# A change to a kernel

A Trainium2 kernel in Tile. Each change is traced through the code before it is run; then its result is given, and at the end why.

## The inputs

From the reference program:

~~~python
D_MODEL = 1024
BATCH = 1
SEQ = 1024
DEPTH = 1
HEAD_DIM = 64
HEADS_PER_GROUP = 4
DILATED_GROUPS = ((128, 1), (512, 4), (2048, 16))
N_ATTN_GROUPS = len(DILATED_GROUPS)
N_ATTN_HEADS = N_ATTN_GROUPS * HEADS_PER_GROUP
ATTN_WIDTH = N_ATTN_HEADS * HEAD_DIM
ATTN_OUT_WIDTH = HEADS_PER_GROUP * HEAD_DIM
BLOCK = 128
N_BUCKETS = 32
MAX_DISTANCE = 2048
NEG_INF = -1e30
SSM_GROUP = 16
SSM_WIDTH = 512
SSM_GROUPS = SSM_WIDTH // SSM_GROUP
SSM_STATE = 64
DT_MIN = 1e-3
DT_MAX = 1e-1
D_FF = 2816
EPS = 1e-6
IN_WIDTH = 3 * ATTN_WIDTH + SSM_WIDTH + 2 * D_MODEL
kernel_name = "hybrid_dilated_attn_s5_macaron"
~~~

The reference program's inputs, by name, type and shape:

~~~text
x: float32 [1, 1024, 1024]
ffn1_norm: float32 [1, 1024]
ffn1_w_gate: float32 [1, 1024, 2816]
ffn1_w_up: float32 [1, 1024, 2816]
ffn1_w_down: float32 [1, 2816, 1024]
mix_norm: float32 [1, 1024]
w_in: float32 [1, 1024, 4864]
gate_bias: float32 [1, 2048]
rel_bias_table: float32 [32, 12]
ssm_a_re: float32 [1, 32, 64]
ssm_a_im: float32 [1, 32, 64]
ssm_log_dt: float32 [1, 32]
ssm_b_re: float32 [1, 32, 64, 16]
ssm_b_im: float32 [1, 32, 64, 16]
ssm_c_re: float32 [1, 32, 16, 64]
ssm_c_im: float32 [1, 32, 16, 64]
ssm_d: float32 [1, 512]
ssm_w_glu: float32 [1, 512, 1024]
w_attn_branch: float32 [1, 256, 1024]
w_ssm_branch: float32 [1, 512, 1024]
w_out: float32 [1, 1024, 1024]
ffn2_norm: float32 [1, 1024]
ffn2_w_gate: float32 [1, 1024, 2816]
ffn2_w_up: float32 [1, 1024, 2816]
ffn2_w_down: float32 [1, 2816, 1024]
final_norm: float32 [1024]
~~~

## The kernel

This version passes the check below. Parts that the changes do not touch are left out, as marked.

~~~python
import math
from contextlib import ExitStack
import numpy as np
import concourse.bass as bass
import concourse.tile as tile
from concourse import mybir
from concourse._compat import with_exitstack
F32 = mybir.dt.float32
F32R = mybir.dt.float32r
I32 = mybir.dt.int32
AF = mybir.ActivationFunctionType
OP = mybir.AluOpType
AX = mybir.AxisListType
S = 1024
D = 1024
KD = 8
NT = 8
FF = 2816
NF = FF // 128
EPS = 1e-6
NEG = -1e30
DIL = (1, 4, 16)
NB, MAXD = 32, 2048
def _bucket(dist):
    if dist < NB // 2:
        return dist
    v = np.log(np.float32(dist) / np.float32(NB // 2)) / np.float32(math.log(MAXD / (NB // 2)))
    return min(NB // 2 + int(np.float32(v) * np.float32(NB - NB // 2)), NB - 1)
class _Recorder:
    def __init__(self, engine, ops):
        self._engine, self._ops = engine, ops
    def __getattr__(self, name):
        f = getattr(self._engine, name)
        return lambda *a, **k: self._ops.append(lambda: f(*a, **k))
@with_exitstack
def tile_layer(ctx: ExitStack, tc: tile.TileContext, w, out: bass.AP, taps=None):
    nc = tc.nc
    ctx.enter_context(tc.manual_schedule())
    consts = ctx.enter_context(tc.tile_pool(name="consts", bufs=1))
    sb = ctx.enter_context(tc.tile_pool(name="sb", bufs=1))
    ps = ctx.enter_context(tc.tile_pool(name="ps", bufs=1, space=bass.MemoryType.PSUM))
    dram = ctx.enter_context(tc.tile_pool(name="dram", bufs=1, space=bass.MemoryType.DRAM))
    V, A, G, P = nc.vector, nc.scalar, nc.gpsimd, nc.tensor
    def bank(i):
        return ps.tile([128, 512], F32, name=f"bank{i}", tag=f"bank{i}")
    def slot(name, dt=F32):
        return sb.tile([128, 1024], dt, name=name, tag="g", bufs=41)
    def half_slot(name):
        return sb.tile([128, 512], F32, name=name, tag="h", bufs=15)
    def two(name):
        t = slot(name)
        return t[:, :512], t[:, 512:]
    def dt_(shape, name):
        return dram.tile(list(shape), F32, name=name)
    def split(hi, lo, src, scale=None, e=None):
        if scale is None:
            A.copy(out=hi, in_=src)
            (e or V).tensor_tensor(out=lo, in0=src, in1=hi.bitcast(F32), op=OP.subtract)
        else:
            A.activation(out=hi, in_=src, func=AF.Copy, scale=scale)
            V.scalar_tensor_tensor(lo, src, scale, hi.bitcast(F32), op0=OP.mult, op1=OP.subtract)
    pid = half_slot("pid")[:, :128]
    G.iota(pid, pattern=[[1, 128]], base=0, channel_multiplier=-1, allow_small_or_imprecise_dtypes=True)
    ident = consts.tile([128, 128], F32, name="ident")
    V.tensor_scalar(ident, pid, 0.0, None, op0=OP.is_equal)
    gains = consts.tile([128, 3, KD], F32, name="gains")
    gbias = consts.tile([128, 16], F32, name="gbias")
# ... lines 68 to 70 left out
    def load_to(n):
        while st["load"] < min(n, len(loads)):
            raws[st["load"]] = loads[st["load"]]()
            st["load"] += 1
    def pump(to):
        to = min(to, len(makes))
        while st["make"] < to:
            while st["pre"] < min(st["make"] + st["pre_ahead"], len(makes)):
                need, pre = makes[st["pre"]][:2]
                load_to(need)
# ... lines 81 to 84 left out
            st["make"] += 1
            nx = makes[min(st["make"], len(makes) - 1)]
            load_to(nx[0] + min(st["rb"], nx[3]))
    def next_unit(ahead=None):
        n = st["use"]
        st["use"] += 1
        pump(n + 1 + (st["ahead"] if ahead is None else ahead))
        return units.pop(n)
    def pair(name):
        t = slot(name, F32R)
        return t[:, :512], t[:, 512:]
    def plain(dma):
        i = len(loads)
        def load():
            r = slot("wraw")
            dma(r)
            return r
        def make():
            hi, lo = slot("whi", F32R), slot("wlo", F32R)
            split(hi, lo, raws.pop(i), None, G)
            return hi, lo
        loads.append(load)
        makes.append((i + 1, None, make, 9))
    def small(src):
        i = len(loads)
        def load():
            r = half_slot("araw")
            nc.sync.dma_start(out=r, in_=src)
            return r
        def make():
            p = pair("ap")
            split(p[0], p[1], raws.pop(i))
            return p
        loads.append(load)
        makes.append((i + 1, None, make, 9))
    def cols(ap, c0, n=128):
        k = ap.shape[0] // 128
        src = ap.rearrange("(k p) c -> p k c", p=128)[:, :, c0:c0 + n]
        plain(lambda r: nc.sync.dma_start(out=r.rearrange("p (k c) -> p k c", k=k), in_=src))
    def mm3(pt, lhs, rhs, start, stop, more=False):
        P.matmul(pt, lhsT=lhs[0], rhs=rhs[0], start=start, stop=False, skip_group_check=more)
        P.matmul(pt, lhsT=lhs[0], rhs=rhs[1], start=False, stop=False, skip_group_check=more)
        P.matmul(pt, lhsT=lhs[1], rhs=rhs[0], start=False, stop=stop, skip_group_check=more)
    HALF = (slice(0, 512), slice(512, 1024))
    def proj(pt, u, rhs, off=0, step=128, k0=0, k1=None):
        n = len(rhs)
        for k in range(k0, n if k1 is None else k1):
            kk = slice(off + step * k, off + step * k + 128)
            mm3(pt, (u[0][:, kk], u[1][:, kk]), rhs[k], k == 0, k == n - 1)
    X, XN, SS = {}, {}, {}
    def squares(t, cs, i, dve=False):
        if t not in XN:
            if t % 4 == 0:
                SS[t // 4] = sb.tile([128, 5, 4], F32, name="ss", tag="ss", bufs=2)
            XN[t] = slot("xn")
        o, x, acc = XN[t][:, cs], X[t][:, cs], SS[t // 4][:, i, t % 4:t % 4 + 1]
        if dve:
            V.tensor_tensor_reduce(o, x, x, 1.0, 0.0, OP.mult, OP.add, acc)
        else:
            A.activation(out=o, in_=x, func=AF.Square, accum_out=acc)
        if i == 3:
            G.tensor_scalar(acc, acc, 1.0 / D, EPS, op0=OP.mult, op1=OP.add)
    def rstd(t, E):
        y, r, m, p, z = (SS[t // 4][:, i, t % 4:t % 4 + 1] for i in range(5))
        E.tensor_scalar(y, y, 1.0 / D, p, op0=OP.mult, op1=OP.add)
        E.tensor_scalar(z, y, -0.5, None, op0=OP.mult)
        E.tensor_scalar(r.bitcast(I32), y.bitcast(I32), -0.5, float(0x5F3759DF), op0=OP.mult, op1=OP.add)
        for _ in range(3):
            E.tensor_scalar(m, r, r, z, op0=OP.mult, op1=OP.mult)
            E.tensor_scalar(r, m, 1.5, r, op0=OP.add, op1=OP.mult)
    pend = []
    def settle(left=0):
        while len(pend) > left:
            pend.pop(0)()
    def norm_to(t):
        h, i = divmod(t, 4)
        V.tensor_scalar(XN[t], X[t], SS[h][:, 1, i:i + 1], None, op0=OP.mult)
    def rstd_first(h, i0, i1, E):
        y, r, m, _, z = (SS[h][:, i, i0:i1] for i in range(5))
        E.tensor_scalar(y, y, 1.0 / D, EPS, op0=OP.mult, op1=OP.add)
        E.tensor_scalar(z, y, -0.5, None, op0=OP.mult)
        E.tensor_scalar(r.bitcast(I32), y.bitcast(I32), -0.5, float(0x5F3759DF), op0=OP.mult, op1=OP.add)
# ... lines 167 to 174 left out
    def norm_act(t):
        h, i = divmod(t, 4)
        A.activation(out=XN[t], in_=X[t], func=AF.Copy, scale=SS[h][:, 1, i:i + 1])
    def turned(h, k, b):
        pt = bank(b)
        for i in range(4):
            P.transpose(pt[:, i * 128:(i + 1) * 128], XN[4 * h + i][:, k * 128:(k + 1) * 128], ident)
        return pt
    def h_seven(h, gi, banks, H, pts=None):
        def put(name, k, f, e=None):
            p = pair(name)
            split(p[0], p[1], f, None, e)
            H[name][k] = p
        if h == 0:
            settle()
            H.update({n: [None] * 4 for n in ("b11", "b21", "b22", "T1", "T2", "T3", "T4")})
            for k in range(KD):
                n = ("b11", "b21")[k // 4]
                pt = pts[k] if pts else turned(h, k, banks[k % len(banks)])
                H[n][k % 4] = hi, lo = pair(n)
                A.activation(out=hi, in_=pt, func=AF.Copy, scale=gains[:, gi, k:k + 1])
                V.scalar_tensor_tensor(lo, pt, gains[:, gi, k:k + 1], hi.bitcast(F32), op0=OP.mult, op1=OP.subtract)
                if k % 2:
                    yield
            for i in range(4):
                del XN[i]
            return
        t2 = [slot("t2") for _ in range(2)]
        T2 = [t2[k // 2][:, HALF[k % 2]] for k in range(4)]
        F = {}
        def tt(e, o, a, b, op=OP.subtract):
            e.tensor_tensor(out=o, in0=a, in1=b, op=op)
        def whole(n, k):
            hi, lo = H[n][k]
            tt(G, F[n, k], hi.bitcast(F32), lo.bitcast(F32), OP.add)
        def block(n, k, kd):
            pt = turned(h, kd, banks[(2 * k + kd // 4) % len(banks)])
            A.activation(out=F[n, k], in_=pt, func=AF.Copy, scale=gains[:, gi, kd:kd + 1])
        for k in range(4):
            F["b11", k], F["b12", k] = two("F1")
            whole("b11", k)
        yield
        for k in range(4):
            F["b21", k], F["b22", k] = two("F2")
            whole("b21", k)
        yield
        settle()
        for k in range(5):
            if k < 4:
                block("b12", k, k)
                block("b22", k, 4 + k)
                tt(G, F["b11", k], F["b12", k], F["b11", k])
                if k == 3:
                    for i in range(4, 8):
                        del XN[i]
            if 0 < k < 5:
                tt(V, T2[k - 1], F["b22", k - 1], F["b11", k - 1])
                put("T2", k - 1, T2[k - 1])
                tt(V, F["b12", k - 1], F["b22", k - 1], F["b12", k - 1])
            if k < 4:
                yield
        H["go"] = True
        yield
        for k in range(4):
            put("T1", k, F["b11", k])
            put("T3", k, F["b12", k])
            del F["b11", k], F["b12", k]
            tt(G, F["b21", k], F["b21", k], T2[k])
        yield
        del t2, T2
        for i in range(2):
            for k in (2 * i, 2 * i + 1):
                put("b22", k, F["b22", k])
                put("T4", k, F["b21", k], G)
                del F["b22", k], F["b21", k]
            yield
    HEADS = 4
    FIRST = ("a11", "a12", "S2")
    SEVEN = ("a11", "S2", "a12", "S1", "S3", "S4", "a22")
    def seven(ap, c0):
        c = {}
        def load(d2):
            def f():
                r = slot("wraw").rearrange("p (k c) -> p k c", k=4)
                src = ap[512 * d2:512 * d2 + 512, c0:c0 + 256].rearrange("(k p) c -> p k c", p=128)
                nc.sync.dma_start(out=r, in_=src)
                c[f"a1{d2 + 1}"], c[f"a2{d2 + 1}"] = r[:, :, :128], r[:, :, 128:]
                return None
            return f
        def comb(name, a, b, op, into=None):
            def f():
                o = c[into] if into else half_slot(name).rearrange("p (k c) -> p k c", k=4)
                G.tensor_tensor(out=o, in0=c[a], in1=c[b], op=op)
                c[name] = o
            return f
        pre = {"S2": (comb("S1", "a21", "a22", OP.add), comb("S2", "S1", "a11", OP.subtract)),
               "S3": (comb("S3", "a11", "a21", OP.subtract, "a21"),),
               "S4": (comb("S4", "a12", "S2", OP.subtract, "S2"),)}
        def make(name):
            def f():
                p = pair("wp")
                pv = [x.rearrange("p (k c) -> p k c", k=4) for x in p]
                split(pv[0], pv[1], c[name])
                if name == "S1":
                    del c["S1"]
                return p
            return f
        return load(0), load(1), {n: ((lambda fs=pre[n]: [f() for f in fs]) if n in pre else None, make(n))
                                  for n in SEVEN}
    def seven_units(ms):
        i, us = len(loads), ms[:HEADS]
        for d in range(2):
            loads.extend(m[d] for m in us)
        for x, n in enumerate(FIRST):
            makes.extend((i + (j + 1 if x == 0 else len(us) + j + 1),) + m[2][n] + (min(x, 1) * 0,)
                         for j, m in enumerate(us))
        i = len(loads)
        for j, m in enumerate(us):
            makes.extend((i,) + m[2][n] + (max(0, 2 * j - 2),) for n in SEVEN if n not in FIRST)
        for m in ms[HEADS:]:
            i = len(loads)
            loads.extend(m[:2])
            makes.extend((i + (1 if n == "a11" else 2),) + m[2][n] + (9,) for n in SEVEN)
    aD = dt_((NF // 2, 7, 128, 512), "aD")
    def ffn_units(i):
        g, u, d = (w[f"ffn{i}_w_{n}"][0] for n in ("gate", "up", "down"))
        ms = [seven(x, 256 * c) for c in range(NF // 2) for x in (g, u)]
        seven_units(ms)
        down_units(d, NF // 2, lambda n, c: small(aD[c, n]))
    MID = "in the middle of a product"
    def product(pt, a, b, new):
        for k in range(4):
            kk = slice(128 * k, 128 * k + 128)
            mm3(pt, (a[0][:, kk], a[1][:, kk]), b[k], new and k == 0, k == 3, not new)
            if k == 1:
                yield MID
    class Stores(list):
        def extend(self, items):
            list.extend(self, [(2, o, t, None) for o, t in items])
        def add(self, o, t, then=None):
            self.append((2, o, t, then))
        def step(self):
            new = [(n - 1, *r) for n, *r in self]
            self[:] = [x for x in new if x[0] > 0]
            for n, o, t, then in new:
                if n <= 0:
                    nc.sync.dma_start(out=o, in_=t)
                    if then:
                        then()
        def flush(self):
            while self:
                self.step()
    def sevens(H, second_half, n, banks, head_banks, spare, emit, each, scale=lambda m: None, freed=None):
        head = {}
        def keep(m, pt):
            s1 = half_slot("s1")
            if scale(m) is None:
                A.copy(out=s1, in_=pt)
            else:
                A.activation(out=s1, in_=pt, func=AF.Copy, scale=scale(m))
            return s1
        def plus(m, o, pt, t):
            if scale(m) is None:
                V.tensor_tensor(out=o, in0=pt, in1=t, op=OP.add)
            else:
                V.scalar_tensor_tensor(o, pt, scale(m), t, op0=OP.mult, op1=OP.add)
        def first(ms):
            for m in ms:
                pa = bank(head_banks[m])
                yield from product(pa, next_unit(), H["b11"], True)
                head[m] = (pa, keep(m, pa))
                next(second_half, None)
                yield
            for m in ms:
                yield from product(head[m][0], next_unit(), H["b21"], False)
                next(second_half, None)
                yield
            while "go" not in H:
                next(second_half)
                yield
            for m in ms:
                px = bank(spare[m])
                yield from product(px, next_unit(), H["T2"], True)
                plus(m, head[m][1], px, head[m][1])
                next(second_half, None)
                yield
        def used(m, name):
            if freed is not None and m == n - 1:
                del H[name]
                freed.append(name)
        def matrix(m):
            b0, b1, b2 = banks(m)
            if m in head:
                pa, s1 = head.pop(m)
                emit(m, (0, 0), pa, None)
            else:
                pa = bank(b0)
                yield from product(pa, next_unit(), H["b11"], True)
                used(m, "b11")
                s1 = keep(m, pa)
                yield
                px = bank(b1)
                yield from product(px, next_unit(), H["T2"], True)
                used(m, "T2")
                plus(m, s1, px, s1)
                yield
                yield from product(pa, next_unit(), H["b21"], False)
                used(m, "b21")
                emit(m, (0, 0), pa, None)
                yield
            py = bank(b2)
            yield from product(py, next_unit(), H["T1"], True)
            used(m, "T1")
            s2 = half_slot("s2")
            plus(m, s2, py, s1)
            yield
            pz = bank(b1)
            yield from product(pz, next_unit(), H["T3"], True)
            used(m, "T3")
            emit(m, (1, 1), pz, s2)
            yield
            yield from product(py, next_unit(), H["b22"], False)
            used(m, "b22")
            emit(m, (0, 1), py, s1)
            yield
            yield from product(pz, next_unit(), H["T4"], False)
            used(m, "T4")
            emit(m, (1, 0), pz, s1)
            yield
# ... lines 404 to 410 left out
    def gate_up(H, second_half):
        SG, late, AB, slow = {}, Stores(), {}, []
        def emit(m, blk, pt, sbf):
            c, up = divmod(m, 2)
            if not up:
                t = half_slot("sg")
                if sbf is None:
                    A.activation(out=t, in_=pt, func=AF.Silu)
                else:
                    V.tensor_tensor(out=t, in0=pt, in1=sbf, op=OP.add)
                    A.activation(out=t, in_=t, func=AF.Silu)
                SG[blk] = t
            else:
# ... lines 424 to 435 left out
            def tt(o, a, b, op):
                def f():
                    if o == "S1":
                        ab["S1"], ab["S2"] = two("S12")
                    elif o not in ab:
                        ab[o] = half_slot(o)
                    G.tensor_tensor(out=ab[o], in0=ab[a], in1=ab[b], op=op)
                    store(o)
                return f
            def store(*names):
                late.extend((aD[c, LEFT.index(n)], ab[n]) for n in names)
# ... lines 447 to 449 left out
        def each():
            if slow:
                slow.pop(0)()
            late.step()
# ... lines 454 to 457 left out
    LEFT = ((0, 0), (1, 0), "S2", "S1", "S4", (0, 1), (1, 1))
    def down_units(d, n, left):
        ev, od, t1 = {}, {}, {}
        def load(x, c, r):
            def f():
                x[c] = slot("wraw")
                nc.sync.dma_start(out=x[c], in_=d[128 * r:128 * r + 128, :])
            return f
        def tt(o, a, b, op):
            return lambda: G.tensor_tensor(out=o(), in0=a(), in1=b(), op=op)
        def t1_(c):
            def f():
                t1[c] = half_slot("T1")
                G.tensor_tensor(out=t1[c], in0=od[c][:, HALF[1]], in1=ev[c][:, HALF[0]], op=OP.subtract)
            return f
        for m in range(7):
            for c in range(n):
                def e(i, c=c):
                    return lambda: ev[c][:, HALF[i]]
                def o(i, c=c):
                    return lambda: od[c][:, HALF[i]]
# ... lines 479 to 484 left out
                def make(raw=raw):
                    p = pair("wp")
                    split(p[0], p[1], raw())
                    return p
                makes.append((len(loads), pre, make, 9))
                left(m, c)
    def down(n, src, scale, before, after, flag=None, tail=4):
        U1, U2, U4 = [{} for _ in range(3)]
        pts, late = {}, min(4, n - 1)
        def load_x_(h):
            for t in range(4 * h, 4 * h + 4):
                X[t] = slot("x")
                nc.sync.dma_start(out=X[t], in_=src(t))
        def onto(t, hh, v):
            V.scalar_tensor_tensor(X[t][:, HALF[hh]], v, scale, X[t][:, HALF[hh]], op0=OP.mult, op1=OP.add)
        def prod(m, side, new, tail, fin, first=None):
            U = {}
            def acc(c, i):
                wu, a = U[c]
                if new and c == 0:
                    pts[side, i] = bank(4 * side + i)
                tt = slice(128 * i, 128 * i + 128)
                mm3(pts[side, i], (a[0][:, tt], a[1][:, tt]), wu, new and c == 0, c == n - 1, not new)
# ... lines 508 to 524 left out
        def keep1(i, pt):
            U1[i], U2[i] = two("U")
            A.copy(out=U1[i], in_=pt)
        def keep(U):
            def f(i, pt):
                if i not in U:
                    U[i], U[i + 1] = two("U")
                V.tensor_tensor(out=U[i], in0=pt, in1=U1[i], op=OP.add)
            return f
        def x0(c):
            if c == 0:
                load_x_(0)
        def mix0(c):
            if c < 4:
                onto(c, 0, pts.pop((0, c)))
                before(c, 0)
                onto(c, 1, U1.pop(c))
        def x1(c):
            if c == 0:
                load_x_(1)
            if late <= c < late + 4:
                i = c - late
                onto(4 + i, 1, U4.pop(i))
                onto(4 + i, 0, U2.pop(i))
        def end0(i, pt):
            onto(i, 1, pt)
            after(i, 1)
        def end1(i, pt):
            onto(4 + i, 0, pt)
            after(4 + i, 0)
        def x1_done(c):
            if c < 4:
                before(4 + c, 1)
# ... lines 558 to 565 left out
        yield from prod(6, 0, False, tail, end1, x1_done)
    def when(flag, gen):
        while not flag:
            yield
        yield from gen
    Ed = dt_((12, 128, 384), "Ed")
    def later(n, gen):
        for _ in range(n):
            yield
        yield from gen
    E1 = dt_((12, 384), "E1")
    def bias_tables():
        for g, d in enumerate(DIL):
            tab = consts.tile([4, NB], F32, name=f"tab{g}")
# ... lines 580 to 599 left out
    def bias_tile(g, hp):
        t = half_slot("T").rearrange("p (j k) -> p j k", j=2)
        src = bass.AP(tensor=Ed.tensor, offset=Ed.offset + (4 * g + 2 * hp) * 49152 + 127,
                      ap=[[383, 128], [49152, 2], [1, 256]])
        nc.sync.dma_start(out=t, in_=src)
        if DIL[g] == 16:
            G.memset(t[64:128, :, 128:192], NEG)
        return t
    T5 = 8
    PW = consts.tile([128, 2, 16, T5 + 1], F32, name="PW")
    AW = consts.tile([128, 2, 16, T5], F32, name="AW")
    AIS = consts.tile([128, 2, 16], F32, name="AIS")
    ARE = consts.tile([128, 16, 4], F32, name="ARE")
    AIE = consts.tile([128, 2, 16, 4], F32, name="AIE")
    BB = consts.tile([128, 2, 16, 16], F32, name="BB")
    BD = consts.tile([128, 2, 16, 2, 16], F32, name="BD")
    CT = consts.tile([128, 2, 16, 16], F32, name="CT")
    DC = consts.tile([128, 4], F32, name="DC")
    DEL = consts.tile([128, 16], F32, name="DEL")
    Kd = dt_((4, 128, 256), "Kd")
    MAGIC = 12582912.0
    def s5_base():
# ... lines 622 to 626 left out
        A.dma_start(out=raw[:, 0], in_=w["ssm_a_re"][0].rearrange("(p a) n -> p (a n)", a=2))
        A.dma_start(out=raw[:, 1], in_=w["ssm_a_im"][0].rearrange("(p a) n -> p (a n)", a=2))
        ld = sb.tile([16, 2], F32, name="ld", tag="ld")
        A.dma_start(out=ld, in_=w["ssm_log_dt"][0].rearrange("(p a) -> p a", a=2))
        A.dma_start(out=DC, in_=w["ssm_d"][0].rearrange("(u p) -> p u", p=128), allow_slow_non_contiguous=True)
# ... lines 632 to 638 left out
        pt = bank(7)
# ... lines 640 to 645 left out
        V = _Recorder(nc.vector, ops)
        ct = half_slot("ct")
        def tt(o, a, b, op):
            V.tensor_tensor(out=o, in0=a, in1=b, op=op)
        def rne(o, x, scale):
            V.tensor_scalar(o, x, scale, None, op0=OP.mult)
            V.tensor_scalar(o, o, MAGIC, None, op0=OP.add)
            V.tensor_scalar(o, o, -MAGIC, None, op0=OP.add)
        def poly(o, x, cs):
            V.tensor_scalar(o, x, cs[0], cs[1], op0=OP.mult, op1=OP.add)
            for c in cs[2:]:
                tt(o, o, x, OP.mult)
                V.tensor_scalar(o, o, c, None, op0=OP.add)
        def pow2(o, k):
            V.tensor_scalar(zi[0], k, 127.0, 8388608.0, op0=OP.add, op1=OP.mult)
            V.tensor_copy(out=o, in_=zi[0].bitcast(F32))
# ... lines 662 to 704 left out
        V.tensor_scalar(c, c, 1.0, None, op0=OP.add)
        V.tensor_copy(out=zi[1], in_=k)
        V.tensor_scalar(zi[2], zi[1], 1, None, op0=OP.bitwise_and)
        V.tensor_copy(out=b1, in_=zi[2])
        V.tensor_scalar(zi[2], zi[1], 2, None, op0=OP.bitwise_and)
        ss, sc = z[12], z[13]
        V.tensor_copy(out=ss, in_=zi[2])
        tt(sc, ss, b1, OP.add)
        V.tensor_scalar(ss, ss, -1.0, 1.0, op0=OP.mult, op1=OP.add)
        V.tensor_scalar(z[14], sc, 1.0, None, op0=OP.is_ge)
        V.tensor_scalar(sc, sc, 3.0, None, op0=OP.is_lt)
# ... lines 716 to 725 left out
        are, aim = PW[:, 0, :, 1], PW[:, 1, :, 1]
# ... lines 727 to 739 left out
        V.reciprocal(out=den, in_=den)
        tt(cr, cr, den, OP.mult)
        tt(ci, ci, den, OP.mult)
        def cmul(o, a, b, shape):
            t = ct
            n = int(np.prod(shape))
            tv = t[:, :n]
            if len(shape) == 2:
                tv = tv.rearrange("p (a b) -> p a b", b=shape[1])
            tt(tv, a[1], b[1], OP.mult)
            tt(o[0], a[0], b[0], OP.mult)
            tt(o[0], o[0], tv, OP.subtract)
            tt(tv, a[1], b[0], OP.mult)
            tt(o[1], a[0], b[1], OP.mult)
            tt(o[1], o[1], tv, OP.add)
# ... lines 755 to 762 left out
        def powers(X_, first):
            have = 1
            while have < T5:
                n = min(have, T5 - have)
                o = [X_[:, i, :, first + have:first + have + n] for i in range(2)]
                a = [X_[:, i, :, first:first + n] for i in range(2)]
                b = [X_[:, i, :, first + have - 1:first + have].to_broadcast([128, 16, n]) for i in range(2)]
                cmul(o, a, b, (16, n))
                have += n
# ... lines 772 to 784 left out
        V.tensor_copy(out=AIS[:, 1], in_=AW[:, 1, :, 0])
        V.tensor_reduce(out=DEL, in_=ident.rearrange("p (g c) -> p c g", c=16), axis=AX.X, op=OP.add)
# ... lines 787 to 807 left out
    def s5_tile(ut):
        q4 = slice(4 * ut, 4 * ut + 4)
        def v4(t):
            return t.rearrange("p (q j c) -> p q j c", q=4, j=T5)
        def bj(x):
            return x[:, q4, None, :].to_broadcast([128, 4, T5, 16])
# ... lines 814 to 816 left out
        U = slot("U").rearrange("p (g x) -> p g x", g=8)
# ... lines 818 to 821 left out
        W, CA = two("W"), slot("CA")
        CAv = [CA[:, 512 * i:512 * i + 512] for i in range(2)]
        t1 = half_slot("t1")
        def pw(i, lo):
            return PW[:, i, q4, lo:lo + T5, None].to_broadcast([128, 4, T5, 16])
        for o, X_, lo, sg in ((W, BB, 0, 1), (CAv, CT, 1, -1)):
# ... lines 828 to 834 left out
        WT = slot("WT")
# ... lines 836 to 856 left out
        V.tensor_copy(out=ks[:, 144:256], in_=pk[:, 16:128])
# ... lines 858 to 872 left out
        KT = slot("KT").rearrange("p (g x) -> p g x", g=8)
# ... lines 874 to 891 left out
        E = m12[:, 256:384].rearrange("p (i q k) -> p i q k", i=2, q=4)
        V.tensor_copy(out=E[:, :, :, 0:15], in_=Vr[:, :, :, 0:15, T5 - 1])
# ... lines 894 to 903 left out
        def bE(i):
            return E[:, i, :, 0:15, None].to_broadcast([128, 4, 15, T5])
        def bA(i):
            return AW[:, i, q4, None, :].to_broadcast([128, 4, 15, T5])
# ... lines 908 to 915 left out
        Y = slot("Y").rearrange("p (q a x) -> p q a x", q=4, a=2)
        pts = (bank(6), bank(7))
# ... lines 918 to 935 left out
    def s5_all():
        for ut in range(4):
            for _ in s5_tile(ut):
                late5.step()
                yield
        while len(saved) < 22:
            yield
        fetch(0, "vqk")
        late5.flush()
        done["s5"] = 4
    QKV, TB = {}, {}
# ... lines 947 to 949 left out
    def t_order(t, d):
        return t.rearrange("p (r i) -> p i r", r=d)
    def fetch(it, names):
        for n in names:
            QKV[it, n] = slot("qkv")
            nc.sync.dma_start(out=QKV[it, n], in_=Pd[n][it])
        if "k" in names:
            TB[it] = bias_tile(it % 3, it // 3)
    def attention():
        I, SS, PP, EX = {}, {}, {}, {}
        def nk(it, b):
            return 256 if (it % 3 == 0 and b > 0) or (it % 3 == 1 and b % 2) else 128
        def scores(it, b):
            if b == 0:
                I[it, "stt"] = sb.tile([128, 2, 2, 8], F32, name="stt", tag="stt", bufs=2)
# ... lines 965 to 969 left out
            S_ = half_slot("S").rearrange("p (j k) -> p j k", j=2)
# ... lines 971 to 977 left out
            nm = sb.tile([128, 2], F32, name="nm", tag="nm", bufs=3)
# ... lines 979 to 984 left out
        def exps(it, b):
            S_, n, stt, nm = EX.pop((it, b))
            for j in range(2):
                A.activation(out=S_[:, j, :n], in_=S_[:, j, :n], func=AF.Exp, bias=nm[:, j:j + 1],
                             accum_out=stt[:, 1, j, b:b + 1])
        def turn(it, b):
            n = nk(it, b)
            pt, S_ = bank(6), SS.pop((it, b))
            for j in range(2):
                for c in range(n // 128):
                    P.transpose(pt[:, 256 * j + 128 * c:256 * j + 128 * c + 128],
                                S_[:, j, 128 * c:128 * c + 128], ident)
            PP[it, b] = half_slot("PT").rearrange("p (j k) -> p j k", j=2)
            src = pt.rearrange("p (j k) -> p j k", j=2)
            A.copy(out=PP[it, b][:, :, :n], in_=src[:, :, :n])
# ... lines 1000 to 1016 left out
        def turn_v(it, h):
            if h == 0:
                I[it, "v"] = slot("v").rearrange("p (b c) -> p b c", b=8)
            vT, pt = QKV[it, "v"], bank(6)
            for b in range(4):
                P.transpose(pt[:, 128 * b:128 * b + 128], vT[:, 512 * h + 128 * b:512 * h + 128 * b + 128], ident)
            A.copy(out=I[it, "v"][:, 4 * h:4 * h + 4, :], in_=pt.rearrange("p (b c) -> p b c", b=4))
            if h:
                del QKV[it, "v"]
        def sums(it):
            stt, pt = I.pop((it, "stt")), bank(4)
            for i in range(2):
                P.transpose(pt[:16, 128 * i:128 * i + 128], stt[:, i].rearrange("p j b -> p (j b)"), ident)
            I[it, "s2"] = s2 = half_slot("s2")[:16, :256].rearrange("p (i x) -> p i x", i=2)
            V.tensor_copy(out=s2, in_=pt[:16, :256].rearrange("p (i x) -> p i x", i=2))
        def sums_out(it):
            s2 = I.pop((it, "s2"))
            for i in range(2):
                nc.sync.dma_start(out=Sd[it, i].rearrange("j (b x) -> (j b) x", x=128), in_=s2[:, i])
            done["stat"] += 1
        def out_(it):
            nc.sync.dma_start(out=Od[it], in_=I.pop((it, "Uo")))
            done["out"] += 1
        SP, TL, VL, TV = 10, 3, 5, 1
# ... lines 1041 to 1062 left out
    def chunked(dr, base, j, d):
        m = 128 // d
        if d == 1:
            ap = [[128, 8], [1, 128]]
        else:
            ap = [[m, 8], [S // d, d], [1, m]]
        return bass.AP(tensor=dr.tensor, offset=dr.offset + base + j * 1024, ap=ap)
    def combine(hp):
        def vw(t, d):
            return t if d == 1 else t.rearrange("p (r i) -> p i r", r=d)
        def nat(t, d):
            return t if d == 1 else t.rearrange("p (i r) -> p i r", r=d)
        c1, c2 = slot("c1")[:16], slot("c2")[:16]
        R = [c1[:, 256 * g:256 * g + 256].rearrange("p (i x) -> p i x", i=2) for g in range(3)]
        M = c1[:, 768:896]
# ... lines 1078 to 1087 left out
        V.tensor_tensor(out=nat(M, 4), in0=nat(R[0][:, 0], 4), in1=vw(R[1][:, 0], 4), op=OP.max)
        V.tensor_tensor(out=nat(M, 16), in0=nat(M, 16), in1=vw(R[2][:, 0], 16), op=OP.max)
        for g, d in enumerate(DIL):
            V.tensor_tensor(out=nat(Eg[:, g], d), in0=vw(R[g][:, 0], d), in1=nat(M, d), op=OP.subtract)
        A.activation(out=Eg, in_=Eg, func=AF.Exp)
# ... lines 1093 to 1095 left out
        V.tensor_tensor(out=nat(M, 4), in0=nat(R[0][:, 1], 4), in1=vw(R[1][:, 1], 4), op=OP.add)
        V.tensor_tensor(out=nat(M, 16), in0=nat(M, 16), in1=vw(R[2][:, 1], 16), op=OP.add)
        V.reciprocal(out=M, in_=M)
# ... lines 1099 to 1129 left out
    def att_all():
        while done["s5"] < 4:
            yield
        for _ in range(6):
            yield
        yield from attention()
    def att_sum(hp):
        while done["stat"] < 3 * hp + 3:
            yield
        yield
        yield from combine(hp)
    Gd = dt_((16, 128, 1024), "Gd")
    Pd = {n: dt_((6, 128, 1024), "Pd" + n) for n in "qkv"}
    MATS = [("u", 0), ("u", 1)] + [(n, g) for g in range(3) for n in "qkv"] + [("g", i) for i in range(8)]
    saved = set()
    def mixer_units():
        wi = w["w_in"][0]
        ms = [seven(wi, {"q": 0, "k": 768, "v": 1536, "u": 2304, "g": 2816}[n] + 256 * i) for n, i in MATS]
        seven_units(ms)
    def project(H, second_half, freed):
        tiles, late = {}, Stores()
        def emit(m, blk, pt, t):
# ... lines 1152 to 1166 left out
                def nat(x):
                    return x.rearrange("p (m j) -> p m j", j=T5)
# ... lines 1169 to 1172 left out
                def nat(x):
                    return x if d == 1 else x.rearrange("p (i r) -> p i r", r=d)
            if t is None:
                A.activation(out=dst, in_=nat(pt), func=AF.Copy, scale=0.125 if n == "q" else 1.0)
            elif n == "q":
                V.scalar_tensor_tensor(dst, nat(pt), 0.125, nat(t), op0=OP.mult, op1=OP.add)
            else:
                V.tensor_tensor(out=dst, in0=nat(pt), in1=nat(t), op=OP.add)
            if blk in ((0, 1), (1, 0)):
# ... lines 1182 to 1185 left out
                late.add(o, tiles.pop((m, j)), lambda: saved.add(key))
        yield from sevens(H, second_half, len(MATS), lambda m: ((0, 1, 2), (3, 2, 0), (4, 0, 3), (5, 3, 1))[m] if m < HEADS
                          else tuple((3 * m + i) % 4 for i in range(3)), (0, 3, 4, 5), (2, 1, 6, 7),
                          emit, late.step, lambda m: 0.125 if MATS[m][0] == "q" else None, freed)
# ... lines 1190 to 1192 left out
        def glu_unit(o):
            def f(r):
                rv = r.rearrange("p (k a c) -> p k a c", k=4, a=2)
                for a in range(2):
                    nc.sync.dma_start(out=rv[:, :, a, :], in_=gl.rearrange("(k p) c -> p k c", p=128)
                                      [:, :, 512 * a + 128 * o:512 * a + 128 * o + 128])
            return f
# ... lines 1200 to 1206 left out
    MS = {}
    def tanh_half(o, x):
        A.activation(out=o, in_=x, func=AF.Tanh, scale=0.5)
    def gated(o, pt, t):
        V.scalar_tensor_tensor(o, t, 1.0, pt, op0=OP.add, op1=OP.mult)
    ys = [[None] * 4, [None] * 4]
    def ssm_in(k):
        raw = slot("yr")
        nc.sync.dma_start(out=raw, in_=Yd[k])
        yield
        yield
        src = raw.rearrange("p (j m) -> p m j", j=T5)
        for h in range(2):
            p = ys[h][k] = pair("yp")
            pv = [x.rearrange("p (m j) -> p m j", j=T5) for x in p]
            split(pv[0], pv[1], src[:, 64 * h:64 * h + 64], None, G)
        yield
    def ssm_out():
        def gate(m):
            MS[m] = slot("gs")
            nc.sync.dma_start(out=MS[m], in_=Gd[8 + m])
        y2 = [[], []]
        for o in range(4):
            u = next_unit()
            if o > 1:
                gate(o - 2)
# ... lines 1233 to 1253 left out
        for m in range(8):
            if m % 2 == 0:
                ws = next_unit()
            tanh_half(MS[m], MS[m])
            if m < 6:
# ... lines 1259 to 1267 left out
    def out_operands(wo):
        wr = {}
        def load(k):
            def f():
                wr[k] = slot("wraw")
                nc.sync.dma_start(out=wr[k], in_=wo[128 * k:128 * k + 128, :])
            return f
        def left(k, h):
            def make():
                p = pair("ap")
                split(p[0], p[1], raw_m[k // 2].pop((k % 2, h)))
                return p
            makes.append((len(loads), None, make, 9))
        def right(k, hh):
            def make():
                p = pair("wp")
                split(p[0], p[1], wr[k][:, HALF[hh]])
                if hh:
                    del wr[k]
                return p
            makes.append((len(loads), None, make, 9))
        for k in range(KD):
            loads.append(load(k))
# ... lines 1291 to 1295 left out
    def out_product(src, before, after, flag):
        W, L, pts = {}, {}, {}
        def load_x_(h):
            for t in range(4 * h, 4 * h + 4):
                X[t] = slot("x")
                nc.sync.dma_start(out=X[t], in_=src(t))
        def acc(hh, i, k):
            if k == 0:
                pts[hh, i] = bank(4 * hh + i if flag == [] else i)
            tt = slice(128 * i, 128 * i + 128)
            mm3(pts[hh, i], (L[k][0][:, tt], L[k][1][:, tt]), W[k, hh], k == 0, k == KD - 1)
        def done_(t, hh):
            V.tensor_tensor(out=X[t][:, HALF[hh]], in0=pts.pop((hh, t % 4)), in1=X[t][:, HALF[hh]], op=OP.add)
            (after if hh else before)(t, hh)
        tail = 2
        for k in range(KD):
            if k == 1:
                load_x_(0)
            W[k, 0], W[k, 1], L[k] = next_unit(), next_unit(), next_unit()
            if k < KD - tail:
                for hh in range(2):
                    for i in range(4):
                        acc(hh, i, k)
                    yield
                del L[k]
        for i in range(4):
            for hh in range(2):
                for k in range(KD - tail, KD):
                    acc(hh, i, k)
                done_(i, hh)
            yield
        L.clear()
        flag.append(True)
        for hh in range(2):
            tail = 4 if hh else 1
            for k in range(KD):
                if hh == 0:
                    L[k] = next_unit()
                    if k == 1:
                        load_x_(1)
                if k < KD - tail:
                    for i in range(4):
                        acc(hh, i, k)
                    del W[k, hh]
                    if hh:
                        del L[k]
                    yield
            for i in range(4):
                for k in range(KD - tail, KD):
                    acc(hh, i, k)
                done_(4 + i, hh)
                if hh or i == 3:
                    yield
            for k in range(KD - tail, KD):
                del W[k, hh]
    def attn_out():
        ga = {}
        def gate(m):
            ga[m] = slot("ga")
            nc.sync.dma_start(out=ga[m], in_=Gd[m])
        gate(0)
        gate(1)
        for m in range(8):
            if m % 4 == 0:
                wa = next_unit()
            tanh_half(ga[m], ga[m])
            if m < 6:
# ... lines 1363 to 1372 left out
    def run(main, *side, often=()):
        side = list(side)
        for x in main:
            for s in list(side):
                if (x != MID or s in often) and next(s, "end") == "end":
                    side.remove(s)
        return side
    pace = [2]
    def fast(gen):
        n = 0
        while True:
            n += pace[0]
            while n >= 8:
                n -= 8
                if next(gen, "end") == "end":
                    return
            yield
    def drain(side):
        while side:
            for s in list(side):
                if next(s, "end") == "end":
                    side.remove(s)
    def tile_of(ap):
        return lambda t: ap[t]
    xin = w["x"][0].rearrange("(t p) d -> t p d", p=128)
    def load_x(h):
        for i in range(4):
            X[4 * h + i] = slot("x")
            nc.sync.dma_start(out=X[4 * h + i], in_=xin[4 * h + i])
    load_x(0)
    nc.sync.dma_start(out=gains[:, 0], in_=w["ffn1_norm"][0].rearrange("(k p) -> p k", p=128),
                      allow_slow_non_contiguous=True)
    ffn_units(1)
# ... lines 1406 to 1410 left out
    def gain_in(i, nm):
        G.dma_start(out=gains[:, i], in_=w[nm][0].rearrange("(k p) -> p k", p=128), allow_slow_non_contiguous=True)
    def other_gains():
        gain_in(1, "mix_norm")
        gain_in(2, "ffn2_norm")
        G.dma_start(out=gbias, in_=w["gate_bias"][0].rearrange("(m p) -> p m", p=128), allow_slow_non_contiguous=True)
        yield
    def sq_first(t, hh):
        squares(t, HALF[hh], 3)
    def normed(keep, norm=norm_to):
        def f(t, hh):
            squares(t, HALF[hh], 0)
            rstd(t, V if t == 7 else G)
            nc.sync.dma_start(out=keep[t], in_=X[t])
            def g():
                norm(t)
                del X[t]
            pend.append(g)
            settle(1)
        return sq_first, f
    H = {}
    ALL = slice(0, D)
    pts = [bank(k) for k in range(KD)]
    def turn_first(i):
        for k in range(KD):
            P.transpose(pts[k][:, i * 128:(i + 1) * 128], XN[i][:, k * 128:(k + 1) * 128], ident)
    squares(0, ALL, 0)
    rstd_first(0, 0, 1, V)
# ... lines 1439 to 1449 left out
    for i in range(4):
        del X[i]
    turn_first(2)
    turn_first(3)
    pump(1)
    for i, _ in enumerate(h_seven(0, 0, None, H, pts)):
        if i in (1, 3):
            pump(1 + (i + 1) // 2)
    del pts
    def late_half():
        for t in range(4, 8):
            squares(t, ALL, 0, t & 1)
        rstd_first(1, 0, 4, V)
        yield
        for t in range(4, 8):
            (norm_to, norm_act)[t % 2](t)
            del X[t]
        for _ in range(1):
            yield
        yield from h_seven(1, 0, (2, 3, 4, 5), H)
    drain(run(gate_up(H, late_half()), later(30, other_gains()), later(40, bias_tables()), later(60, s5_base())))
    H = {}
    half0 = []
    drain(run(down(NF // 2, tile_of(xin), 0.5, *normed(X1), half0),
              when(half0, later(3, h_seven(0, 1, (4, 5, 6, 7), H)))))
    st.update(ahead=2, rb=3)
    pace[0] = 10
    freed = []
    def ssm_first(k):
        while len(freed) < k + 1:
            yield
        yield from ssm_in(k)
    att = fast(att_all())
    side = run(project(H, later(0, h_seven(1, 1, (1, 2, 6, 7), H)), freed), s5_all(),
               att, att_sum(0), att_sum(1),
               *(ssm_first(k) for k in range(4)),
               often=(att,))
# ... lines 1487 to 1491 left out
    H = {}
    half0 = []
    st.update(ahead=7, pre_ahead=2)
    drain(run(out_product(tile_of(X1), *normed(X2, norm_act), half0),
              when(half0, later(9, h_seven(0, 2, (4, 5, 6, 7), H)))))
    st.update(ahead=4, rb=4, pre_ahead=2)
    drain(run(gate_up(H, later(1, h_seven(1, 2, (2, 3, 4, 5), H)))))
    fg = slot("fgain")
    A.dma_start(out=fg, in_=w["final_norm"][None, :].to_broadcast([128, D]))
    def gain_first(t, hh):
        squares(t, HALF[hh], 3)
        V.tensor_tensor(out=X[t][:, HALF[hh]], in0=X[t][:, HALF[hh]], in1=fg[:, HALF[hh]], op=OP.mult)
    def to_out(t, hh):
        squares(t, HALF[hh], 0)
        h, i = divmod(t, 4)
        rstd(t, V if t == 7 else G)
        def g():
            r, o = SS[h][:, 1, i:i + 1], out[0, t * 128:(t + 1) * 128]
            A.activation(out=XN[t][:, HALF[1 - hh]], in_=X[t][:, HALF[1 - hh]], func=AF.Copy, scale=r)
            V.scalar_tensor_tensor(XN[t][:, HALF[hh]], X[t][:, HALF[hh]], r, fg[:, HALF[hh]],
                                   op0=OP.mult, op1=OP.mult)
            nc.sync.dma_start(out=o[:, HALF[hh]], in_=XN[t][:, HALF[hh]])
            A.dma_start(out=o[:, HALF[1 - hh]], in_=XN[t][:, HALF[1 - hh]])
        pend.append(g)
        settle(1 if t < 7 else 2)
    drain(run(down(NF // 2, tile_of(X2), 0.5, gain_first, to_out, tail=6)))
    settle()
_INS = ["x", "ffn1_norm", "ffn1_w_gate", "ffn1_w_up", "ffn1_w_down", "mix_norm", "w_in", "gate_bias",
        "rel_bias_table", "ssm_a_re", "ssm_a_im", "ssm_log_dt", "ssm_b_re", "ssm_b_im", "ssm_c_re",
        "ssm_c_im", "ssm_d", "ssm_w_glu", "w_attn_branch", "w_ssm_branch", "w_out", "ffn2_norm",
        "ffn2_w_gate", "ffn2_w_up", "ffn2_w_down", "final_norm"]
def kernel(**inputs):
# ... lines 1524 to 1530 left out
    for name in _INS:
        a = _np.ascontiguousarray(inputs[name])
        arrays[f"in_{name}_dram"] = a
        args[name] = nc.dram_tensor(f"in_{name}_dram", a.shape, _mybir.dt.from_np(a.dtype),
                                    kind="ExternalInput").ap()
    o = nc.dram_tensor("out_0_dram", (1, S, D), _mybir.dt.float32, kind="ExternalOutput").ap()
# ... lines 1537 to 1541 left out
~~~

## The check

Each version is built for the chip and then run in the instruction-level simulator with its race detector on. The run must end, and the outputs must be finite and agree with the reference within bounds. A version can fail by a data race, a semaphore race, a deadlock, NaN or inf, wrong values, a read of memory that it has not written, or a refusal by the build. The simulator fills memory that was never written with NaN and refuses most reads of bytes that still belong to an earlier tile. Tile gives a tile its slot at its first write; tiles of one tag take their slots in the order in which the code first writes them, while other ready work may be reordered; a deadlock over slots is found when the kernel is built.

## Change 1, to the kernel above

~~~diff
--- before.py
+++ after.py
@@ -143,7 +143,7 @@
         else:
             A.activation(out=o, in_=x, func=AF.Square, accum_out=acc)
         if i == 3:
-            G.tensor_scalar(acc, acc, 1.0 / D, EPS, op0=OP.mult, op1=OP.add)
+            (V if t > 3 else G).tensor_scalar(acc, acc, 1.0 / D, EPS, op0=OP.mult, op1=OP.add)
     def rstd(t, E):
         y, r, m, p, z = (SS[t // 4][:, i, t % 4:t % 4 + 1] for i in range(5))
         E.tensor_scalar(y, y, 1.0 / D, p, op0=OP.mult, op1=OP.add)
@@ -185,6 +185,10 @@
             p = pair(name)
             split(p[0], p[1], f, None, e)
             H[name][k] = p
+        F = H.setdefault("F", {})
+        def blocks(k):
+            F["T1", k], F["T3", k] = two("F1")
+            F["T4", k], F["b22", k] = two("F2")
         if h == 0:
             settle()
             H.update({n: [None] * 4 for n in ("b11", "b21", "b22", "T1", "T2", "T3", "T4")})
@@ -193,6 +197,10 @@
                 pt = pts[k] if pts else turned(h, k, banks[k % len(banks)])
                 H[n][k % 4] = hi, lo = pair(n)
                 A.activation(out=hi, in_=pt, func=AF.Copy, scale=gains[:, gi, k:k + 1])
+                if not pts:
+                    if k < 4:
+                        blocks(k)
+                    A.activation(out=F[("T1", "T4")[k // 4], k % 4], in_=pt, func=AF.Copy, scale=gains[:, gi, k:k + 1])
                 V.scalar_tensor_tensor(lo, pt, gains[:, gi, k:k + 1], hi.bitcast(F32), op0=OP.mult, op1=OP.subtract)
                 if k % 2:
                     yield
@@ -201,52 +209,43 @@
             return
         t2 = [slot("t2") for _ in range(2)]
         T2 = [t2[k // 2][:, HALF[k % 2]] for k in range(4)]
-        F = {}
         def tt(e, o, a, b, op=OP.subtract):
             e.tensor_tensor(out=o, in0=a, in1=b, op=op)
-        def whole(n, k):
-            hi, lo = H[n][k]
-            tt(G, F[n, k], hi.bitcast(F32), lo.bitcast(F32), OP.add)
-        def block(n, k, kd):
-            pt = turned(h, kd, banks[(2 * k + kd // 4) % len(banks)])
-            A.activation(out=F[n, k], in_=pt, func=AF.Copy, scale=gains[:, gi, kd:kd + 1])
+        if gi == 0:
+            for k in range(4):
+                blocks(k)
+            for n, o in (("b11", "T1"), ("b21", "T4")):
+                for k in range(4):
+                    hi, lo = H[n][k]
+                    tt(G, F[o, k], hi.bitcast(F32), lo.bitcast(F32), OP.add)
+                yield
+        settle()
         for k in range(4):
-            F["b11", k], F["b12", k] = two("F1")
-            whole("b11", k)
+            g1 = gains[:, gi, k:k + 1]
+            p1, p2 = (turned(h, 4 * j + k, banks[(2 * k + j) % len(banks)]) for j in range(2))
+            A.activation(out=F["b22", k], in_=p2, func=AF.Copy, scale=gains[:, gi, 4 + k:5 + k])
+            V.scalar_tensor_tensor(F["T1", k], p1, g1, F["T1", k], op0=OP.mult, op1=OP.subtract)
+            tt(V, T2[k], F["b22", k], F["T1", k])
+            put("T2", k, T2[k])
+            V.scalar_tensor_tensor(F["T3", k], p1, g1, F["b22", k], op0=OP.mult, op1=OP.subtract)
+            if k == 3:
+                for i in range(4, 8):
+                    del XN[i]
+            yield
+        H["go"] = True
         yield
         for k in range(4):
-            F["b21", k], F["b22", k] = two("F2")
-            whole("b21", k)
-        yield
-        settle()
-        for k in range(5):
-            if k < 4:
-                block("b12", k, k)
-                block("b22", k, 4 + k)
-                tt(G, F["b11", k], F["b12", k], F["b11", k])
-                if k == 3:
-                    for i in range(4, 8):
-                        del XN[i]
-            if 0 < k < 5:
-                tt(V, T2[k - 1], F["b22", k - 1], F["b11", k - 1])
-                put("T2", k - 1, T2[k - 1])
-                tt(V, F["b12", k - 1], F["b22", k - 1], F["b12", k - 1])
-            if k < 4:
-                yield
-        H["go"] = True
-        yield
-        for k in range(4):
-            put("T1", k, F["b11", k])
-            put("T3", k, F["b12", k])
-            del F["b11", k], F["b12", k]
-            tt(G, F["b21", k], F["b21", k], T2[k])
+            put("T1", k, F["T1", k])
+            put("T3", k, F["T3", k])
+            del F["T1", k], F["T3", k]
+            tt(V, F["T4", k], F["T4", k], T2[k])
         yield
         del t2, T2
         for i in range(2):
             for k in (2 * i, 2 * i + 1):
                 put("b22", k, F["b22", k])
-                put("T4", k, F["b21", k], G)
-                del F["b22", k], F["b21", k]
+                put("T4", k, F["T4", k])
+                del F["b22", k], F["T4", k]
             yield
     HEADS = 4
     FIRST = ("a11", "a12", "S2")
@@ -264,11 +263,11 @@
         def comb(name, a, b, op, into=None):
             def f():
                 o = c[into] if into else half_slot(name).rearrange("p (k c) -> p k c", k=4)
-                G.tensor_tensor(out=o, in0=c[a], in1=c[b], op=op)
+                V.tensor_tensor(out=o, in0=c[a], in1=c[b], op=op)
                 c[name] = o
             return f
         pre = {"S2": (comb("S1", "a21", "a22", OP.add), comb("S2", "S1", "a11", OP.subtract)),
-               "S3": (comb("S3", "a11", "a21", OP.subtract, "a21"),),
+               "S3": (comb("S3", "a21", "a11", OP.subtract, "a21"),),
                "S4": (comb("S4", "a12", "S2", OP.subtract, "S2"),)}
         def make(name):
             def f():
@@ -1420,7 +1419,7 @@
     def normed(keep, norm=norm_to):
         def f(t, hh):
             squares(t, HALF[hh], 0)
-            rstd(t, V if t == 7 else G)
+            rstd(t, V if t > 3 else G)
             nc.sync.dma_start(out=keep[t], in_=X[t])
             def g():
                 norm(t)
@@ -1504,7 +1503,7 @@
     def to_out(t, hh):
         squares(t, HALF[hh], 0)
         h, i = divmod(t, 4)
-        rstd(t, V if t == 7 else G)
+        rstd(t, V if t > 3 else G)
         def g():
             r, o = SS[h][:, 1, i:i + 1], out[0, t * 128:(t + 1) * 128]
             A.activation(out=XN[t][:, HALF[1 - hh]], in_=X[t][:, HALF[1 - hh]], func=AF.Copy, scale=r)
~~~

### Trace

1. Diff in order.
 - `squares`/`rstd`: some [128,1] statistics move from G to V (SS tile).
 - `h_seven`: `F` moves into `H["F"]`. `blocks(k)` makes two tag "g" slots per k. With `pts` None, the first half also copies each `pt` into `F["T1",k]` or `F["T4",k]`.
 - Second half: rebuilt on `p1`, `p2` with V operations. T3 changes sign, `whole`/`block` disappear, and T4 moves to V.
 - `comb`: G to V, and S3 changes sign.
 - `normed`/`to_out`: `rstd` runs on V for t > 3.

2. Statistics. `(V if t > 3 else G)` writes slot 3 of SS. `rstd(t, E)` then reads it as `p` on V for t = 4..7. The operands are SBUF, fp32, [128,1]. Tile orders the accesses, so V reading its own write gets the wait that the Trainium skill says a same-engine read-after-write needs. Closed.

3. Algebra. Old T1 = b12 − b11; new: `p1*g1 - F["T1"]`, where F["T1"] holds b11. T2 = b22 − T1, unchanged. Old T3 = b22 − b12; new = b12 − b22. S3 was a11 − a21 and is now a21 − a11, so S3·T3 is unchanged. T4 = b21 − T2, unchanged. S3 writes `c["a21"]` in place; S1, its other reader, runs in the earlier S2 group. Both `gate_up` and `project` take H from `h_seven`. No sign error.

4. First writer of each F. For gi = 0, the first half has `pts`, so no copy; the second half calls `blocks` and G writes T1 and T4 from hi + lo. For gi = 1, 2, ACT writes T1 at k = 0..3 and T4 at k = 4..7, in the same H that the second half receives. b22 is written by ACT from p2, and T3 by V, before `put`. Nothing unwritten is read.

5. Operands. `scalar_tensor_tensor(F["T1", k], p1, g1, F["T1", k])` has one PSUM tensor, one SBUF tensor and a pointer scalar. The skill's limit of one PSUM tensor input for VectorE holds. `comb` on V has SBUF inputs from partition 0. Legal.

6. Banks. Do `p1` and `p2` of k = 3 stay referenced while `first` takes banks 6 and 7? `matrix` keeps local `px = bank(b1)` alive when it writes `pz = bank(b1)`, so a lingering name does not block reuse; the last access decides. Closed.

7. The comb move. V now waits on weight loads in its queue. Those loads are traced earlier, so the move alone makes no cycle unless slots run out. That leaves the slots.

8. Slot demand for tag "g" (41) where F is taken earlier: first half of gi = 2, alongside `out_product`. `when(half0, later(9, ...))` makes steps 1 to 9 after the flag empty. Main yields: hh = 0 gives k = 0..6 and one at i = 3, steps 1 to 8; hh = 1 with tail 4 gives k = 0..3 at steps 9 to 12, then t = 4..7 at steps 13 to 16. So `h_seven` does k = 0,1 at step 10, 2,3 at step 11, 4,5 at step 12, 6,7 at step 13.

9. Live slots for k = 0..3, crediting even PE work up to t = 4's tail:
 - W[4..7, 1]: 4, and L[4..7]: 4, read until t = 7.
 - X[4..7]: 4.
 - XN[0..3]: 4, read until the k = 7 transposes; XN[4..7]: 4, written by `sq_first`.
 - Weights: `st.update(ahead=7, pre_ahead=2)`, so the last `L[k] = next_unit()` makes seven further units. If these are the FFN2 ones, they are four a11 and three a12 pairs, 7 slots; `load_to` for a12 needs 4 + j + 1, so all 8 `wraw` are loaded and still needed by later units.
 Total 4+4+4+8+7+8 = 35. Lines fixing the unit order and part of `pump` are left out; the order follows from `next_unit` use.

10. Old code: one H pair per k, 36..39 after k = 3 and 41 after k = 5. The pairs for k = 6, 7 exceed 41. Does that stop the passing code? Their transposes need only banks 6 and 7, freed by k = 2 and 3. PE then goes on to the t = 5..7 tails in banks 1..3, which need no new H pair, and releases W and L, 8 slots. So the excess resolves, which agrees with the passing build.

11. New code: each k < 4 takes an H pair and an F1 slot. After k = 0: 37; k = 1: 39; k = 2: 41. At k = 3, `H[n][k % 4] = hi, lo = pair(n)` needs a 42nd slot for ACT's first write.
 Who can release one? W and L's tail need the t = 5..7 matmuls. These follow, in PE's in-order matmul stream, the k = 7 transposes traced at step 13. Those use `banks[7 % 4]` = bank 7, held by k = 3's tile until ACT's copies and V's `lo` read it. ACT is waiting for the slot. XN[0..3] also need the k = 7 transposes.
 X[4..7] and XN[4..7] need later V/ACT work, which waits for the remaining products. The wraw and wp slots need FFN2 products, later on PE. The ring closes: ACT k = 3 → slot → PE tail → k = 7 transposes → bank 7 → ACT k = 3.

12. Could reordering escape? Tiles of a tag are first written in code order, and the schedule here is manual, so the ring stands if the count of 35 is right. A slack of two or three slots would undo it; the left-out lines of `pump` and the unit list limit certainty.

13. The gi = 1 first half likewise takes eight slots early beside `down`, whose raw weight slots are live; parts of `down_units` and `prod` are left out, so that total is not formed.

14. Weighing: values, operands, first writes and banks all close. The fault that stands is the early F slots in the third `h_seven` first half, a slot cycle met at build time. The forecast is a deadlock, with the hidden prefetch lines as the main doubt.

Verdict before the run: it deadlocks (chance of passing: 30 in 100).

### Result

The version deadlocked.

~~~text
DeadlockException: Deadlock detected!
Tile xn_11712 (needed by I-11713, InstActivation from kernel.py::144) is waiting for a slot of tag 'g' of pool 'sb' (bufs=41); all of that tag's slots are held by ap_11409, ap_11436, ap_11439, ap_11442, ap_11445, ap_11448, ap_11451, ap_11570, wp_11110, wp_11201, wp_11212, wp_11263, wp_11298, wp_11333, wp_11368, wp_11403, wp_11589, wp_11612, wp_11629, wp_11646, wp_11663, wp_11680, wp_11697, wraw_11304, wraw_11339, wraw_11374, wraw_11627, wraw_11644, wraw_11661, wraw_11678, wraw_11695, x_11261, x_11592, x_11594, x_11596, x_11598, xn_11462, xn_11490, xn_11519, xn_11548, xn_11705.
Tile bank2_11737 (needed by I-11738, InstMatmult from kernel.py::125) is waiting for a slot of tag 'bank2' (without tag= or offset=, a tile's tag is its name) of pool 'ps' (bufs=1); all of that tag's slots are held by bank2_11581.
If the tiles on a line above must be live at the same time, raise bufs= for their tag or give some of them another tag.
  line 1536, in kernel: with _tile.TileContext(nc) as tc:
~~~

## Trying a fix

The message: `xn_11712`, written by ACT's `Square`, waits for one of 41 "g" slots; PE's `bank2_11737` waits for `bank2_11581`. The holders are 8 `ap`, 15 `wp`, 8 `wraw`, 5 `x` and 5 `xn`, which is 41. This is `out_product` at t = 5, hh = 0. The moved statistic in `squares` makes V wait for that `Square`. V's `done_(6, 0)`, which empties bank 2, is queued behind it. PE therefore cannot start hh = 1, whose products release W and L. Step 2 closed this line wrongly. With G as before, V keeps emptying banks. Step 11's ring is a second shortage: the message's 7 `wp` and 8 `wraw` confirm its base of 35, and k = 0..3 add 8, giving 43. A repair can supply two slots there; fewer prefetched units do so and keep the early F copies.

~~~diff
--- before.py
+++ after.py
@@ -144,5 +144,5 @@
             A.activation(out=o, in_=x, func=AF.Square, accum_out=acc)
         if i == 3:
-            (V if t > 3 else G).tensor_scalar(acc, acc, 1.0 / D, EPS, op0=OP.mult, op1=OP.add)
+            G.tensor_scalar(acc, acc, 1.0 / D, EPS, op0=OP.mult, op1=OP.add)
     def rstd(t, E):
         y, r, m, p, z = (SS[t // 4][:, i, t % 4:t % 4 + 1] for i in range(5))
@@ -1491,5 +1491,5 @@
     H = {}
     half0 = []
-    st.update(ahead=7, pre_ahead=2)
+    st.update(ahead=5, pre_ahead=2)
     drain(run(out_product(tile_of(X1), *normed(X2, norm_act), half0),
               when(half0, later(9, h_seven(0, 2, (4, 5, 6, 7), H)))))
~~~

V no longer waits for the slot of `XN[5]`, so bank 2 is emptied and PE releases W and L. With `ahead=5`, likely five `wp` and six `wraw` are live: 31 + 8 = 39 after k = 3, so bank 7 is emptied and the tail can run even if k = 5 waits. The moved `comb` and `rstd` on V, the tight `gate_up` that follows and the left-out lines of `pump` remain the risks; passing is more likely than not. Chance of passing: 73 in 100.

The patched version passed the check.

The run confirms that the two hunks together pass; it was not run on a chip. Two sentences before the patch say too much. PE had started `hh = 1`: the waiting `bank2_11737` is the tile for i = 2 at k = 0, so the products for i = 0 and 1 of that step had their banks, but W[0, 1] and L[0] are also read for i = 2 and 3 and stayed held. And the message confirms only 15 of the 35 slots of step 9, the prefetched `wp` and `wraw`; the other 20 are a count from the code for a later moment. Returning the statistic to G cures the printed ring and gives up that part of the change. `ahead=5` gives up prefetch depth throughout `out_product`; by count it would leave room for `XN[5]` to `XN[7]` even with V's wait. Neither hunk was run alone, so the need for it against step 11's ring is not proven. Its five and six tiles rest partly on left-out lines of `pump`.

## Why change 1 failed

V's instructions keep the order in which the code writes them under `manual_schedule`, so an operation that waits for ACT also delays the reader of a PSUM bank written after it. That rule is inferred from the code and the message. Before the change G carried this wait: V went on emptying banks, PE reached the `hh` = 1 products, and slots came free although the prefetch was as deep.

On a chip. The build stops while the instructions are being ordered, so no program exists and nothing reaches a chip.

The trace in hindsight. The forecast was right, but by a wrong cause. Step 2 let the fault go with "Closed": it checked data order, not that V's new wait on ACT blocks `done_(6, 0)`. Step 14's "The fault that stands is the early F slots in the third `h_seven` first half" does not name what stopped the build: no F1, F2 or H pair is among the holders, and `xn_11712` stops first. Its claim that the banks all close is false: `bank2_11737` waits in the ring. Step 9's W 4 and L 4 belong to a later moment than the stop. The ring of step 11 was never reached by a run, since the patched version has a shallower prefetch there. Step 10's release order and steps 12 and 13 rested on left-out lines or a guess.

To carry over. When an operation moves to another in-order engine in a slot-full phase, check what stands behind it on that queue: a wait on a tile that needs a slot can block the reader that frees a PSUM bank, and with it the slots.
